# A change to a kernel

A Trainium2 kernel in raw Bass. Each change is traced through the code before it is run; then its result is given, and at the end why.

## The inputs

From the reference program:

~~~python
D_MODEL = 1024
BATCH = 1
SEQ = 256
DEPTH = 1
MOBA_HEADS = 8
MOBA_HEAD_DIM = 64
MOBA_WIDTH = MOBA_HEADS * MOBA_HEAD_DIM
MOBA_BLOCK = 256
MOBA_TOPK = 3
MOBA_QCHUNK = 16
HGRN_HEADS = 4
HGRN_EXPAND = 128
HGRN_HEAD_DIM = 128
HGRN_WIDTH = HGRN_HEADS * HGRN_EXPAND
HGRN_CHUNK = 64
IN_SIZES = (MOBA_WIDTH, MOBA_WIDTH, MOBA_WIDTH,
            HGRN_WIDTH, HGRN_WIDTH, HGRN_WIDTH, HGRN_WIDTH,
            D_MODEL, D_MODEL)
IN_COLS = sum(IN_SIZES)
PEER_HEADS = 8
PEER_NKEYS = 128
PEER_EXPERTS = PEER_NKEYS * PEER_NKEYS
PEER_KEY_DIM = 128
PEER_HALF = PEER_KEY_DIM // 2
PEER_TOPK = 16
PEER_TOKEN_CHUNK = 512
DEEPNORM_ALPHA = (2.0 * DEPTH) ** 0.25
DEEPNORM_BETA = (8.0 * DEPTH) ** -0.25
LN_EPS = 1e-5
RMS_EPS = 1e-6
kernel_name = "hybrid_moba_hgrn2_peer_deepnorm_adaln"
F32 = jnp.float32
_drawn_inputs = setup_inputs
def setup_inputs(seed: int = 0) -> dict:
    key = jax.random.key(seed)
    ks = jax.random.split(key, 20)
    D, L = D_MODEL, DEPTH
    n = jax.random.normal
    return {
        'x': n(ks[0], (BATCH, SEQ, D), F32),
        'c': n(ks[1], (BATCH, D), F32),
        'w_ada': n(ks[2], (L, D, 6 * D), F32) * (0.5 * D ** -0.5),
        'b_ada': n(ks[3], (L, 6 * D), F32) * 0.01,
        'w_in': n(ks[4], (L, D, IN_COLS), F32) * D ** -0.5,
        'w_branch_a': n(ks[5], (L, MOBA_WIDTH, D), F32) * (MOBA_WIDTH ** -0.5 * DEEPNORM_BETA),
        'w_branch_b': n(ks[6], (L, HGRN_WIDTH, D), F32) * (HGRN_WIDTH ** -0.5 * DEEPNORM_BETA),
        'w_out': n(ks[7], (L, D, D), F32) * (D ** -0.5 * DEEPNORM_BETA),
        'hgrn_lb': 1.0 + 0.1 * n(ks[8], (L + 1, HGRN_WIDTH), F32),
        'hgrn_norm_g': 1.0 + 0.01 * n(ks[9], (L, HGRN_WIDTH), F32),
        'ln1_g': 1.0 + 0.01 * n(ks[10], (L, D), F32),
        'ln1_b': 0.01 * n(ks[11], (L, D), F32),
        'peer_wq': n(ks[12], (L, D, PEER_HEADS * PEER_KEY_DIM), F32) * D ** -0.5,
        'peer_subkeys': n(ks[13], (L, PEER_HEADS, 2, PEER_NKEYS, PEER_HALF), F32) * PEER_HALF ** -0.5,
        'peer_u': n(ks[14], (L, PEER_EXPERTS, D), F32) * D ** -0.5,
        'peer_v': n(ks[15], (L, PEER_EXPERTS, D), F32) * DEEPNORM_BETA,
        'ln2_g': 1.0 + 0.01 * n(ks[16], (L, D), F32),
        'ln2_b': 0.01 * n(ks[17], (L, D), F32),
    }
def setup_inputs(seed=0):
    import zlib
    import numpy as np
    out = dict(_drawn_inputs(seed))
    spreads = {}
    factors = {'b_ada': 5.304,
     'hgrn_lb': 23.841,
     'hgrn_norm_g': 200.0,
     'ln1_g': 66.909,
     'ln1_b': 66.349,
     'ln2_g': 194.414,
     'ln2_b': 188.271,
     'w_branch_a': 2.78}
    for name, (base, spread) in spreads.items():
        noise = np.random.default_rng([zlib.crc32(name.encode()), seed]).standard_normal(out[name].shape)
        drawn = base * np.exp(spread * noise) if base else spread * noise
        out[name] = __import__('jax').numpy.asarray(drawn.astype(out[name].dtype))
    for name, factor in factors.items():
        out[name] = (out[name] * factor).astype(out[name].dtype)
    return out
~~~

## The kernel

This version passes the check below. Parts that the changes do not touch are left out, as marked.

~~~python
from contextlib import ExitStack
import concourse.bass as bass
from concourse import mybir
P = 128
F32 = mybir.dt.float32
F32R = mybir.dt.float32r
U32 = mybir.dt.uint32
I32 = mybir.dt.int32
ALU = mybir.AluOpType
ACT = mybir.ActivationFunctionType
AX = mybir.AxisListType.X
T = 256
TT = T // P
D = 1024
KC = D // P
# ... lines 16 to 20 left out
NK = 128
PH = 8
TOPK = 16
ALPHA = 2.0 ** 0.25
# ... lines 25 to 29 left out
BRANCH, WOUT, WQ, NA = 22, 26, 30, 34
NATURAL = set(range(HI, HI + 2)) | set(range(HGATE, HGATE + 2)) | set(range(VA, VA + 2)) | set(range(WOUT, WQ))
DVE_EVAC = set(range(HQ, HQ + 2)) | set(range(HGATE, HGATE + 2)) | set(range(BRANCH, WQ))
NG = NK // 2
RING = 4
FIRST = 6
# ... lines 36 to 50 left out
ADA_W, ADA_SLOTS = 1024, 4
# ... lines 52 to 55 left out
    half, k = (t % 2, t // 2) if t < 2 * KC else (2, t - 2 * KC)
    return half // 2, k, half
def used(b, h=1):
    return 2 * (b - FIRST) + h + 1
# ... lines 60 to 62 left out
def ada_at(b):
    first = 0
    out = []
    for x in range(FIRST, BRANCH + 3):
        n = 0 if x < 9 or x == 19 else 1 if x in (10, 11, 13, 20, 21, 22) else 2
        if x == b:
            out = list(range(first, min(first + n, ADA_TILES)))
        first += n
    assert first >= ADA_TILES
    return out
def layer(nc, xT_d, x_d, c_d, ada1_d, w_ada_d, b_cols_d, b_ada_d, w1_d, ws_d, lb_d, norm_g_d, ln1_g_d, ln1_b_d, ln1_cols_d,
          keys_d, u_d, v_d, ln2_g_d, ln2_b_d, x1_d, gates_d, out_d):
    with ExitStack() as ctx:
        base = nc.sbuf_base + (-nc.sbuf_base) % 64
        def sb(name, at, shape, dt=F32):
            return nc.alloc_sbuf_tensor_at(name, [P] + list(shape), dt, offset=base + 4 * at)
        def sem(name):
            return ctx.enter_context(nc.semaphore(name))
# ... lines 81 to 87 left out
        def small(name, n, dt=F32):
            at = small_at[0]
# ... lines 90 to 118 left out
        bn = small("bn", TT * 4 * 6)
        mv = small("mv", TT * 2)
        std = small("std", TT)
        rstd = small("rstd", TT)
        shift1 = small("shift1", 1)
        shift = small("shift", 1)
# ... lines 125 to 152 left out
        sig_a = sb("sig_a", AR + 17408, [KC, T])
# ... lines 154 to 165 left out
        br_a = sb("br_a", AR + 11264, [2 * T])
# ... lines 167 to 196 left out
        x1_b = sb("x1_b", E0, [TT, D])
        gt2_b = sb("gt2_b", E0 + 2048, [D])
        ln2_g = sb("ln2_g", E0 + 3072, [D])
        ln2_b = sb("ln2_b", E0 + 4096, [D])
        z2 = sb("z2", E0 + 5120, [TT, D])
# ... lines 202 to 207 left out
        pw = [bank("pw0"), bank("pw1")]
        pv = [bank("pv0"), bank("pv1")]
        px = [bank("px0"), bank("px1"), bank("px2"), bank("px3")]
# ... lines 211 to 219 left out
        piece_used = sem("piece_used")
# ... lines 221 to 237 left out
        pool_chain, dve_chain, act_chain = sem("pool_chain"), sem("dve_chain"), sem("act_chain")
# ... lines 239 to 253 left out
        gates_ready, mix_ready, m_hi_ready, m_lo_ready = (sem(s) for s in (
            "gates_ready", "mix_ready", "m_hi_ready", "m_lo_ready"))
        x_landed, keys_cleared, keys_landed = sem("x_landed"), sem("keys_cleared"), sem("keys_landed")
        var_ready, std_ready, x1_ready, x1T_done, h2f_ready = (sem(s) for s in (
            "var_ready", "std_ready", "x1_ready", "x1T_done", "h2f_ready"))
# ... lines 259 to 261 left out
        h2_hi_ready, h2_lo_ready = sem("h2_hi_ready"), sem("h2_lo_ready")
# ... lines 263 to 270 left out
        u_out, u_gated, w_gated = sem("u_out"), sem("u_gated"), sem("w_gated")
        oh_ready, oh_used, g_lower_taken, g_upper_taken = (sem(s) for s in (
            "oh_ready", "oh_used", "g_lower_taken", "g_upper_taken"))
        wsplit_hi, wsplit_lo = sem("wsplit_hi"), sem("wsplit_lo")
        end_landed, y_done = sem("end_landed"), sem("y_done")
        x1_back = sem("x1_back")
        var2_ready, std2_ready, shift_ready, zn_ready, z2_scaled = (sem(s) for s in (
            "var2_ready", "std2_ready", "shift_ready", "zn_ready", "z2_scaled"))
        z2_ready, out0_done = sem("z2_ready"), sem("out0_done")
        block = ctx.enter_context(nc.Block())
        def piece_src(m):
            if m < UP:
                return ws_d[m // 2][:, (m % 2) * 1024:(m % 2 + 1) * 1024]
            src, r = (u_d, m - UP) if m < VP else (v_d, m - VP)
            return src[r // 2][:, (r % 2) * 1024:(r % 2 + 1) * 1024]
        @block.sync
        def _(sp):
            def load_piece(m):
                if m >= RING:
                    sp.wait_ge(lo_ready, m - RING + 1)
                sp.dma_start(raw[:, m % RING], piece_src(m)).then_inc(raw_landed[m % RING], 16)
            def load_block(b):
                load_piece(2 * (b - FIRST))
                load_piece(2 * (b - FIRST) + 1)
            def load_ada1(c):
                s = c % CHUNK_SLOTS
                if c >= CHUNK_SLOTS:
                    sp.wait_ge(part_ready, c - CHUNK_SLOTS + 1)
                if 0 < c < KC - 1:
                    sp.dma_start(ada1[s][:, :, :], ada1_d[c]).then_inc(ada1_landed[s], 16)
                else:
                    sp.dma_start(ada1[s][:, 0:4], ada1_d[c][:, 0:4]).then_inc(ada1_landed[s], 16)
                    sp.dma_start(ada1[s][:, 4:8], ada1_d[c][:, 4:8]).then_inc(ada1_end_landed if c else ada1_head_landed, 16)
            def load_raw1(c):
                s = c % CHUNK_SLOTS
                if c >= CHUNK_SLOTS:
                    sp.wait_ge(lo1_ready, c - CHUNK_SLOTS + 1)
                sp.dma_start(raw1[s][:, :], w1_d[c]).then_inc(raw1_landed[s], 16)
            def load_x(c):
                sp.dma_start(xT[:, c], xT_d[c * P:(c + 1) * P]).then_inc(x_chunk_landed[c], 16)
            def load_ada(t):
                third, k, half = ada_tile(t)
                if t >= ADA_SLOTS:
                    sp.wait_ge(ada_done, t - ADA_SLOTS + 1)
# ... lines 315 to 317 left out
            sp.dma_start(c_col[:, :], c_d).then_inc(c_landed, 16)
            load_ada1(0)
            sp.dma_start(raw1[0][:, 0:FW // 2], w1_d[0][:, 0:FW // 2]).then_inc(raw1_landed[0], 16)
            load_x(0)
            sp.dma_start(raw1[0][:, FW // 2:FW], w1_d[0][:, FW // 2:FW]).then_inc(raw1_head_landed, 16)
# ... lines 323 to 330 left out
            sp.dma_start(norm_g[:, :], norm_g_d.partition_broadcast(P)).then_inc(norm_landed, 16)
            for b in range(FIRST + 2, NA):
# ... lines 333 to 335 left out
                if b == BRANCH + 2:
                    sp.wait_ge(pv_done, HEADS)
                    sp.dma_start(x_nat[:, :, :], x_d.rearrange("(a p) n -> p a n", p=P)).then_inc(x_landed, 16)
                    sp.dma_start(ln_cols[:, :], ln1_cols_d).then_inc(x_landed, 16)
                    sp.wait_ge(o_done, TT)
                    sp.dma_start(gt1[:, :], b_ada_d[0:1, 2 * D:3 * D].rearrange("a n -> (a n)").partition_broadcast(P)) \
                        .then_inc(gt1_bias_landed, 16)
                if b == WQ:
                    sp.wait_ge(keys_cleared, 1)
                    for half in range(2):
                        q = slice(half * DH, (half + 1) * DH)
                        sp.dma_start(keys[q, :, half * NK:(half + 1) * NK], keys_d[q]).then_inc(keys_landed, 16)
            def load_gates(r):
                if r >= RING:
                    sp.wait_ge(w_gated, r - RING + 1)
                sp.dma_start(g_row[:, r % RING], gates_d[r * P * P:(r + 1) * P * P].rearrange("(i t) o -> i (t o)", i=P)) \
                    .then_inc(g_landed[r % RING], 16)
            for m in range(UP, VP + NK):
                if m == VP:
                    sp.wait_ge(scattered, 16 * PH * TOPK)
                    sp.wait_ge(oh_ready, OH)
# ... lines 357 to 362 left out
                if GT2_LOAD <= r < GT2_LOAD + 4 * KC and (r - GT2_LOAD) % 4 == 0:
                    k = (r - GT2_LOAD) // 4
                    if k == 0:
                        sp.wait_ge(piece_used, VP + GT2_ROW)
                    if k >= 2:
                        sp.wait_ge(gt2_summed, k - 1)
                    sp.dma_start(ada2[k % 2][:, :], w_ada_d[k * P:(k + 1) * P, 3 * D:4 * D]).then_inc(ada2_landed[k % 2], 16)
            for half in range(2):
                q = slice(half * 512, (half + 1) * 512)
                sp.wait_ge(z2_ready, half + 1)
                sp.dma_start(out_d[P:2 * P, q], z2[:, 1, q]).then_inc(out_done, 16)
            sp.wait_ge(out_done, 32)
        @block.gpsimd
        def _(pool):
            n = [0]
            def link(ins):
                n[0] += 1
                ins.then_inc(pool_chain, 1)
                pool.wait_ge(pool_chain, n[0])
            def split_lo(m):
                pool.wait_ge(hi_ready, m + 1)
                nc.gpsimd.tensor_tensor(w_lo[:, m % RING], raw[:, m % RING], w_hi[:, m % RING].bitcast(F32), ALU.subtract) \
                    .then_inc(lo_ready, 1)
# ... lines 386 to 433 left out
            for h in range(PH):
                if h:
                    pool.wait_ge(scattered, 16 * TOPK * h)
                for k in range(TOPK):
                    nc.gpsimd.indirect_dma_start(gates_d, bass.IndirectOffsetOnAxis(ap=place[:, h, k:k + 1], axis=0),
                                                 gate[0][:, h, k:k + 1], None, compute_op=ALU.add).then_inc(scattered, 16)
            pool.wait_ge(piece_used, VP + E_ROWS)
            pool.wait_ge(x1_spilled, 16)
            pool.dma_start(x1_b[:, :, :], x1_d.rearrange("(a p) n -> p a n", p=P)).then_inc(x1_back, 16)
            pool.dma_start(ln1_g[:, :], ln1_g_d.partition_broadcast(P)).then_inc(x1_back, 16)
            pool.dma_start(ln1_b[:, :], ln1_b_d.partition_broadcast(P)).then_inc(x1_back, 16)
            pool.dma_start(gt2_b[:, :], b_ada_d[0:1, 5 * D:6 * D].rearrange("a n -> (a n)").partition_broadcast(P)) \
                .then_inc(gt2_bias_landed, 16)
            pool.dma_start(ln2_g[:, :], ln2_g_d.partition_broadcast(P)).then_inc(end_landed, 16)
            pool.dma_start(ln2_b[:, :], ln2_b_d.partition_broadcast(P)).then_inc(end_landed, 16)
            pool.wait_ge(end_landed, 32)
            for half in range(2):
                q = slice(half * 512, (half + 1) * 512)
                pool.wait_ge(zn_ready, half + 1)
                nc.gpsimd.tensor_tensor(z2[:, 0, q], z2[:, 0, q], ln2_g[:, q], ALU.mult).then_inc(z2_scaled, 1)
                pool.wait_ge(z2_scaled, 2 * half + 1)
                nc.gpsimd.tensor_tensor(z2[:, 0, q], z2[:, 0, q], ln2_b[:, q], ALU.add).then_inc(z2_scaled, 1)
                pool.wait_ge(z2_scaled, 2 * half + 2)
                pool.dma_start(out_d[0:P, q], z2[:, 0, q]).then_inc(out0_done, 16)
            pool.wait_ge(out0_done, 32)
        @block.scalar
        def _(act):
            def copy(out, in_, **kw):
                return nc.scalar.activation(out, in_, ACT.Copy, **kw)
            def split_hi(m):
                act.wait_ge(raw_landed[m % RING], 16 * (m // RING + 1))
                if m >= RING:
                    act.wait_ge(piece_used, m - RING + 1)
                copy(w_hi[:, m % RING], raw[:, m % RING]).then_inc(hi_ready, 1)
            def take_query(r):
                act.wait_ge(piece_used, used(WQ + r))
                copy(qpT[:, 2 * r:2 * r + 2], pw[r % 2][:, :].rearrange("p (c t) -> p c t", c=2)).then_inc(act_took, 1)
# ... lines 471 to 527 left out
            for b in range(FIRST + 2, NA):
# ... lines 529 to 532 left out
                act.wait_ge(piece_used, used(e))
                if VA <= e < VA + 2:
                    r = e - VA
                    copy(va[:, :, r * 256:(r + 1) * 256], pw[s][:, :].rearrange("p (a n) -> p a n", a=TT)).then_inc(act_took, 1)
# ... lines 537 to 545 left out
                for lo, dst in ((GA, sig_a), (GB, sig_b)):
                    if lo <= e < lo + 4:
                        r = e - lo
                        copy(dst[:, 2 * r:2 * r + 2], pw[s][:, :].rearrange("p (c t) -> p c t", c=2)).then_inc(act_took, 1)
# ... lines 550 to 609 left out
                if b == 23:
# ... lines 611 to 613 left out
                    last.then_inc(gates_ready, 1)
# ... lines 615 to 621 left out
                if e == WOUT + 3:
# ... lines 623 to 625 left out
                    def h2_columns(t, ks):
                        for k in ks:
# ... lines 628 to 630 left out
                    def h2_hi(t, half):
                        q = slice(half * 4, half * 4 + 4)
                        copy(a_hi[:, q, t * P:(t + 1) * P], h2f[:, q, t * P:(t + 1) * P]).then_inc(h2_hi_ready, 1)
                    root(0)
                    act.wait_ge(shift1_ready, 1)
                    for half in range(2):
                        q = slice(half * 512, (half + 1) * 512)
                        nc.scalar.activation(x1[:, 0, q], x1[:, 0, q], ACT.Identity, scale=rstd[:, 0:1], bias=shift1[:, :]) \
# ... lines 639 to 641 left out
                    h2_columns(0, (0, 1))
                    root(1)
                    h2_columns(0, (2, 3)).then_inc(h2f_act_ready, 1)
                    act.wait_ge(h2f_act_ready, 1)
# ... lines 646 to 655 stand in the diff
                    h2_hi(1, 1)
                    split_block(b)
                if WQ <= e:
                    take_query(e - WQ)
# ... lines 660 to 665 left out
            def split_w(v):
                act.wait_ge(w_gated, v + 1)
                if v >= RING:
                    act.wait_ge(piece_used, VP + v - RING + 1)
                copy(ws_hi[:, v % RING], W[:, v]).then_inc(wsplit_hi, 1)
            def take_upper(n):
                act.wait_ge(oh_used, n + 1)
                row, t = OH_AT[n] // 2 * 2, T - 4 * n - 4
                copy(W[:, row:NK, t:t + 4], px[n % 4][:, :].rearrange("p (t j) -> p j t", t=4)[:, row:NK]) \
                    .then_inc(g_upper_taken, 1)
            for g in range(NG):
# ... lines 677 to 688 left out
                act.wait_ge(piece_used, UP + 2 * g + 2)
# ... lines 690 to 706 left out
            for t in range(TT):
                act.wait_ge(var2_ready, t + 1)
                nc.scalar.activation(std[:, t:t + 1], std[:, t:t + 1], ACT.Sqrt).then_inc(std2_ready, 1)
                if t == 0:
                    act.wait_ge(shift_ready, 1)
                    for half in range(2):
                        nc.scalar.activation(z2[:, 0, half * 512:(half + 1) * 512], px[half][:, :], ACT.Identity,
                                             scale=rstd[:, 0:1], bias=shift[:, :]).then_inc(zn_ready, 1)
        @block.tensor
        def _(pe):
            def three(out, pairs, start=True, stop=True):
                for x, (lh, ll, rh, rl) in enumerate(pairs):
                    nc.tensor.matmul(out, lh, rh, start=start and x == 0, stop=False)
                    nc.tensor.matmul(out, lh, rl, start=False, stop=False)
                    last = nc.tensor.matmul(out, ll, rh, start=False, stop=stop and x == len(pairs) - 1)
                return last
            def weights(m):
                return w_hi[:, m % RING], w_lo[:, m % RING]
            def columns_piece(m, out, act_chunk=0, chunks=KC, cols=P, halves=None, x_hi=a_hi, x_lo=a_lo):
# ... lines 726 to 732 stand in the diff
                    return
                for c in range(cols // P):
                    q = slice(c * P, (c + 1) * P)
                    last = three(out[:, c * T:(c + 1) * T],
# ... lines 737 to 749 stand in the diff
                    q = slice(t * P, (t + 1) * P)
                    for h in range(2):
                        hi, lo = (w.rearrange("p (k c) -> p k c", k=KC // 2) for w in weights(2 * (b - FIRST) + h))
                        last = three(bk[:, 0:256], [(x_hi[:, 4 * h + k, q], x_lo[:, 4 * h + k, q], hi[:, k], lo[:, k])
                                                    for k in range(KC // 2)], start=h == 0, stop=h == 1)
                        if t:
                            last.then_inc(piece_used, 1)
# ... lines 757 to 773 left out
            def first_block(b, c):
                hi, lo = (w[c % 2][:, 256 * b:256 * (b + 1)] for w in (hi1, lo1))
# ... lines 776 to 888 left out
            for b in range(FIRST, NA):
                for h in range(2):
                    m = 2 * (b - FIRST) + h
                    pe.wait_ge(lo_ready, m + 1)
                    if h == 0 and b == FIRST + 1:
                        pe.wait_ge(act_took, evac_count(HF))
                    if h == 0 and b >= FIRST + 2:
                        pe.wait_ge(dve_took if b - 2 in DVE_EVAC else act_took, evac_count(b - 2))
                    if b < BRANCH and b not in NATURAL:
                        columns_piece(m, pw[b % 2][:, h * T:(h + 1) * T])
                    elif b == WQ - 1:
                        if h:
# ... lines 901 to 909 stand in the diff
                        if b < BRANCH + 2 and h == 1:
                            pe.wait_ge(act_hi, 2)
                        columns_piece(m, (pw, pv)[h][b % 2], act_chunk=HG * h, chunks=HG, cols=2 * P,
                                      x_hi=y_hi, x_lo=y_lo)
                    else:
                        if b == WQ and h == 0:
                            transposed_x1()
                        columns_piece(m, pw[b % 2][:, h * T:(h + 1) * T], halves=2 if b == WQ and h == 0 else None)
                after(b)
            def scores(n):
                t, c = divmod(n, PH // 2)
                if t == 0:
                    pe.wait_ge(act_took, evac_count(WQ + c))
# ... lines 923 to 928 left out
            def u_piece(g, e):
                m = UP + 2 * g + e
                pe.wait_ge(lo_ready, m + 1)
                if e == 0:
                    if g < 2:
                        pe.wait_ge(act_took, evac_count(WQ + 2 + g))
# ... lines 935 to 956 left out
            for g in range(NG):
                for e in range(2):
                    u_piece(g, e)
                    if 2 * g + e in OH_AT:
                        one_hots(OH_AT.index(2 * g + e))
                if g in SCORES_AFTER:
# ... lines 963 to 976 stand in the diff
                pe.wait_ge(wsplit_lo, v + 1)
            pe.wait_ge(g_lower_taken, OH)
            pe.wait_ge(g_upper_taken, OH)
            for v in range(NK - RING):
                v_ready(v)
                for t in range(TT):
                    last = v_part(v, t)
                last.then_inc(piece_used, 1)
                if v == GT2_ADD:
                    pe.wait_ge(gt2_summed, KC)
                    for half in range(2):
                        for s in range(2):
# ... lines 989 to 1001 stand in the diff
            chain = {"n": 0, "at": None}
            def link(ins):
                chain["n"] += 1
                ins.then_inc(dve_chain, 1)
                dve.wait_ge(dve_chain, chain["n"] if chain["at"] is None else chain["at"] + chain["n"])
            def mark(ins, s, value):
                ins.then_inc(s, 1)
                dve.wait_ge(s, value)
            def split_lo(m):
                dve.wait_ge(hi_ready, m + 1)
                v.tensor_tensor(w_lo[:, m % RING], raw[:, m % RING], w_hi[:, m % RING].bitcast(F32), ALU.subtract).then_inc(lo_ready, 1)
            def sum_ada(t):
                third, k, half = ada_tile(t)
                dve.wait_ge(ada_landed[t % ADA_SLOTS], 16 * (t // ADA_SLOTS + 1))
                back = 2 if third == 0 else 1
                if t >= back:
                    dve.wait_ge(ada_done, t - back + 1)
                a = acc[:, third, (half % 2) * ADA_W:(half % 2 + 1) * ADA_W]
                if k == 0:
                    ins = v.tensor_scalar(a, ada[:, t % ADA_SLOTS], sc_col[:, k:k + 1], None, ALU.mult)
                else:
                    ins = v.scalar_tensor_tensor(a, ada[:, t % ADA_SLOTS], sc_col[:, k:k + 1], a, ALU.mult, ALU.add)
                ins.then_inc(ada_done, 1)
            def split_lo1(c):
                if c == 0:
                    for h in range(2):
                        q = slice(h * FW // 2, (h + 1) * FW // 2)
                        dve.wait_ge(hi1_ready, h + 1)
                        ins = v.tensor_tensor(lo1[0][:, q], raw1[0][:, q], hi1[0][:, q].bitcast(F32), ALU.subtract)
                    ins.then_inc(lo1_ready, 1)
# ... lines 1032 to 1037 left out
            def sum_part(c, ks):
# ... lines 1039 to 1041 left out
                for k in ks:
# ... lines 1043 to 1047 left out
                    if k < 2:
                        ins = v.tensor_scalar(a, ada1[s][:, k], sc_col[:, k:k + 1], None, ALU.mult)
                    else:
# ... lines 1051 to 1054 left out
                        ins = v.scalar_tensor_tensor(a, ada1[s][:, k], sc_col[:, k:k + 1], a, ALU.mult, ALU.add)
                    if k < KC - 2:
                        ins.then_inc(sum_chain, 1)
                    if k == KC - 1:
                        ins.then_inc(part_ready, 1)
            def h_lo(c):
                dve.wait_ge(h_hi_ready, c + 1)
                v.tensor_tensor(a_lo[:, c], xT[:, c], a_hi[:, c].bitcast(F32), ALU.subtract).then_inc(h_lo_ready, 1)
# ... lines 1063 to 1073 left out
            early, late = range(4), range(4, KC)
            sum_part(0, early)
            dve.wait_ge(small_landed, 16)
            v.tensor_scalar(b_cols[:, :].rearrange("p (k s) -> p k s", s=2)[:, :, 1],
                            b_cols[:, :].rearrange("p (k s) -> p k s", s=2)[:, :, 1], 1.0, None, ALU.add).then_inc(b_cols_ready, 1)
            sum_part(0, late)
            split_lo1(0)
            for c in range(KC):
# ... lines 1082 to 1084 left out
                if c + 1 < KC:
                    sum_part(c + 1, late)
# ... lines 1087 to 1089 left out
            for b in range(FIRST, NA):
                h = b - 13
                if 0 <= h < HEADS:
# ... lines 1093 to 1096 left out
                    if h >= 2:
                        dve.wait_ge(pT_done, h - 1)
                    link(v.scalar_tensor_tensor(prob[:, x], dist[:, :], -(2.0 ** (-8.0 * (h + 1) / HEADS)), px[0][:, 0:3 * P],
                                                ALU.mult, ALU.add))
# ... lines 1101 to 1112 stand in the diff
                        dve.wait_ge(sig_done, r + 1)
                        v.tensor_tensor(qh[:, q], acc_bank(HQ + r)[:, :], qh[:, q], ALU.mult).then_inc(dve_took, 1)
                if HGATE <= e < HGATE + 2:
                    r = e - HGATE
                    dve.wait_ge(sig_done, r + 3)
                    d = sgh[:, :, r * 256:(r + 1) * 256]
                    v.tensor_tensor(d, pw[s][:, :].rearrange("p (a n) -> p a n", a=TT), d, ALU.mult).then_inc(dve_took, 1)
                if b == FIRST + 1:
                    dve.wait_ge(act_took, evac_count(HF + 1))
                    dve.wait_ge(first_done, FIRST)
                    for c in range(HG):
                        q = slice(c * T, (c + 1) * T)
                        last = v.tensor_scalar(lf[:, q], lf[:, q], om_lb[:, c:c + 1], lb_col[:, c:c + 1], ALU.mult, ALU.add)
                    link(last)
                    v.tensor_scalar(kh[:, :], lf[:, :], -1.0, 1.0, ALU.mult, ALU.add).then_inc(f_ready, 1)
                if b == 8:
                    dve.wait_ge(lf_ready, 1)
                    dve.wait_ge(consts, 5)
                    link(v.tensor_tensor_scan(bcum[:, :], scan_m[:, :], lf[:, :], 0.0, ALU.mult, ALU.add))
                    bc = bcum[:, :].rearrange("p (n c) -> p n c", c=CH)
                    full = [P, HG * NCH, CH]
                    v.tensor_tensor(q_e[:, :].rearrange("p (n c) -> p n c", c=CH), bc,
                                    bc[:, :, CH // 2:CH // 2 + 1].broadcast_to(full), ALU.subtract).then_inc(d_ready, 1)
                    v.tensor_tensor(k_l[:, :].rearrange("p (n c) -> p n c", c=CH),
                                    bc[:, :, CH - 1:CH].broadcast_to(full), bc, ALU.subtract).then_inc(d_ready, 1)
# ... lines 1138 to 1155 left out
                if b == 19:
# ... lines 1157 to 1161 left out
                    link(v.tensor_reduce(sumsq[:, :], qh[:, :].rearrange("p (g d) -> p g d", d=P), AX, ALU.add))
                    v.tensor_scalar(sumsq[:, :], sumsq[:, :], 1.0 / P, RMS_EPS, ALU.mult, ALU.add).then_inc(ss_ready, 1)
# ... lines 1164 to 1171 left out
                if b == 19:
                    dve.wait_ge(rms_ready, 1)
                    link(v.reciprocal(rms_i[:, :], rms[:, :]))
                    dve.wait_ge(norm_landed, 16)
                    ov = o_nat[:, :, :].rearrange("p a (h d) -> p (a h) d", d=P)
# ... lines 1177 to 1184 stand in the diff
                        q = slice(t * P, (t + 1) * P)
                        last = v.tensor_tensor(y_lo[:, 4:8, q], src[:, :].rearrange("p (h t) -> p h t", h=HG),
                                               y_hi[:, 4:8, q].bitcast(F32), ALU.subtract)
                    last.then_inc(act_lo, 1)
                if b == 22:
                    dve.wait_ge(act_hi, 2)
                    v.tensor_tensor(y_lo[:, 0:4], yaT[:, :, :], y_hi[:, 0:4].bitcast(F32), ALU.subtract).then_inc(act_lo, 1)
# ... lines 1192 to 1202 stand in the diff
                    if r < 3:
                        split_lo(2 * (b - FIRST) + 1)
                    dve.wait_ge(m_hi_ready, r + 1)
                    mark(v.tensor_tensor(m_lo[:, q].rearrange("p c t -> p (c t)"), mix[:, :],
# ... lines 1207 to 1212 stand in the diff
                    v.tensor_tensor(gt1[:, 0:512], px[0][:, :], gt1[:, 0:512], ALU.add)
                    mark(v.tensor_tensor(gt1[:, 512:1024], px[1][:, :], gt1[:, 512:1024], ALU.add), gt1_ready, 1)
                if WOUT <= e < WQ - 1:
                    r = e - WOUT
                    q = slice(r * 256, (r + 1) * 256)
                    dve.wait_ge(piece_used, used(e))
                    if r == 0:
                        dve.wait_ge(x_landed, 32)
                    ins = v.tensor_tensor(x1[:, :, q], pw[s][:, :].rearrange("p (a n) -> p a n", a=TT),
                                          gt1[:, q].unsqueeze(1).broadcast_to([P, TT, 256]), ALU.mult)
                    mark(ins, dve_took, evac_count(e))
                    for t in range(TT):
                        last = v.scalar_tensor_tensor(x1[:, t, q], x_nat[:, t, q], ALPHA, x1[:, t, q], ALU.mult, ALU.add)
                    link(last)
                    for t in range(TT):
                        last = v.bn_stats(bn[:, (4 * t + r) * 6:(4 * t + r + 1) * 6], x1[:, t, q])
                    if r == 1:
                        dve.wait_ge(mod2_done, 1)
                        v.tensor_tensor(mod2[:, 0:KC], px[2][:, 0:KC], ln_cols[:, 2 * KC:3 * KC], ALU.add)
                        link(v.scalar_tensor_tensor(mod2[:, KC:2 * KC], px[2][:, KC:2 * KC], 1.0, ln_cols[:, 3 * KC:4 * KC],
                                                    ALU.add, ALU.add))
                        link(v.tensor_tensor(sb_cols[:, :], ln_cols[:, 0:KC], mod2[:, KC:2 * KC], ALU.mult))
                        v.tensor_tensor(mod2[:, 0:KC], mod2[:, 0:KC], sb_cols[:, :], ALU.add)
                        v.tensor_tensor(mod2[:, KC:2 * KC], mod2[:, KC:2 * KC], ln_cols[:, KC:2 * KC], ALU.mult).then_inc(mod2_ln_ready, 1)
                if e == WQ - 1:
                    q = slice(3 * 256, 4 * 256)
                    def tile(t):
                        dve.wait_ge(tile0_done if t == 0 else piece_used, 1 if t == 0 else used(e))
                        ins = v.tensor_tensor(x1[:, t, q], (pw, pv)[t][s][:, 0:256], gt1[:, q], ALU.mult)
                        if t:
                            mark(ins, dve_took, evac_count(e))
                        else:
                            link(ins)
                        link(v.scalar_tensor_tensor(x1[:, t, q], x_nat[:, t, q], ALPHA, x1[:, t, q], ALU.mult, ALU.add))
                        link(v.bn_stats(bn[:, (4 * t + 3) * 6:(4 * t + 4) * 6], x1[:, t, q]))
                        link(v.bn_aggr(mv[:, 2 * t:2 * t + 2], bn[:, 24 * t:24 * t + 24]))
                        v.tensor_scalar(std[:, t:t + 1], mv[:, 2 * t + 1:2 * t + 2], LN_EPS, None, ALU.add).then_inc(var_ready, 1)
                    def inverse(t):
                        dve.wait_ge(std_ready, t + 1)
# ... lines 1252 to 1258 stand in the diff
                    inverse(0)
                    v.scalar_tensor_tensor(shift1[:, :], mv[:, 0:1], -1.0, rstd[:, 0:1], ALU.mult, ALU.mult).then_inc(shift1_ready, 1)
                    tile(1)
                    inverse(1)
                    for half in range(2):
                        n = slice(half * 512, (half + 1) * 512)
                        v.tensor_scalar(x1[:, 1, n], x1[:, 1, n], mv[:, 2:3], rstd[:, 1:2], ALU.subtract, ALU.mult) \
                            .then_inc(xn_ready[1], 1)
                    dve.wait_ge(mod2_ln_ready, 1)
                    h2_lo(0, 0)
                    dve.wait_ge(x1T_done, 3)
                    for k in range(4):
# ... lines 1271 to 1278 stand in the diff
            v.tensor_copy(iota_p, iota[:, :])
            iota16 = pv[0][:, 0:TOPK]
            def go(ins):
                chain["n"] += 1
                ins.then_inc(dve_chain, 1)
# ... lines 1284 to 1288 left out
            def upper_half(i):
# ... lines 1290 to 1292 left out
                at["first"] = [go(v.max(top_v[:, a, 0:8], s[a])) for a in range(2)]
                need(at["first"][0])
                v.max_index(top_i[:, 0, 0:8], top_v[:, 0, 0:8], s[0])
                at["cut"] = go(v.match_replace(s_cut[:, 0], top_v[:, 0, 0:8], s[0], NEG))
# ... lines 1297 to 1323 left out
            def next_eight(i):
# ... lines 1325 to 1330 left out
                halves = go(v.tensor_single_scalar(pos2[:, 1], pos[:, :], TOPK - 1, op=ALU.bitwise_and))
# ... lines 1332 to 1342 left out
                at["last"] = go(v.tensor_reduce(ij[i // PH][:, :, i % PH], eq[:, :, :, :], AX, ALU.add))
            at = {}
# ... lines 1345 to 1393 left out
            for i in range(PH, TT * PH):
                for n, step in enumerate(steps):
                    split_lo(m)
# ... lines 1397 to 1406 left out
            def split_w(r):
                dve.wait_ge(wsplit_hi, r + 1)
                if r >= RING:
# ... lines 1410 to 1415 stand in the diff
                if p == OH_AT[0] - 3:
                    one_hots(0)
                    one_hots(1)
                if p in OH_AT:
                    n = OH_AT.index(p)
# ... lines 1421 to 1432 stand in the diff
            gate_w(RING)
            for r in range(RING, NK):
                if r + 1 < NK:
                    gate_w(r + 1)
                split_lo(VP + r)
                split_w(r)
                if GT2_SUM <= r < GT2_SUM + 4 * KC and (r - GT2_SUM) % 4 == 0:
# ... lines 1440 to 1442 left out
                    if k < 2:
                        ins = v.tensor_scalar(a[:, :], ada2[k % 2][:, :], sc_col[:, k:k + 1], None, ALU.mult)
                    else:
                        dve.wait_ge(gt2_summed, k - 1)
                        ins = v.scalar_tensor_tensor(a[:, :], ada2[k % 2][:, :], sc_col[:, k:k + 1], a[:, :], ALU.mult, ALU.add)
                    ins.then_inc(gt2_summed, 1)
                if r == GT2_ADD + 4:
                    dve.wait_ge(gt2_done, 1)
                    dve.wait_ge(gt2_bias_landed, 16)
                    for half in range(2):
                        q = slice(half * 512, (half + 1) * 512)
                        ins = v.tensor_tensor(gt2_b[:, q], pw[half][:, :], gt2_b[:, q], ALU.add)
                    ins.then_inc(gt2_added, 1)
                    dve.wait_ge(gt2_added, 1)
                if r == E_ROWS + 16:
                    dve.wait_ge(x1_back, 48)
                    for t in range(TT):
                        last = v.tensor_tensor(x1_b[:, t], x1_b[:, t], ln1_g[:, :], ALU.mult)
                    link(last)
                    for t in range(TT):
# ... lines 1463 to 1487 stand in the diff
                v.scalar_tensor_tensor(z2[:, 1, q], y[:, :], rstd[:, 1:2], ln2_b[:, q], ALU.mult, ALU.add).then_inc(z2_ready, 1)
def kernel(**inputs):
    import numpy as np
    import concourse.bacc as bacc
    from concourse.bass_utils import run_bass_kernel_spmd
    a = {k: np.asarray(x) for k, x in inputs.items()}
    def columns(w):
# ... lines 1495 to 1501 left out
    qa, ka, va, hq, hf, hi, hg, ga, gb = np.split(w_in, cuts, axis=1)
    br = [a[k][0].reshape(HG, P, 4, 256).transpose(2, 1, 0, 3).reshape(4, P, 1, 1024) for k in ("w_branch_a", "w_branch_b")]
    w1 = np.concatenate([hf, hq, hi], axis=1).reshape(KC, P, FW)
# ... lines 1505 to 1508 left out
    u = a["peer_u"][0].reshape(P, NG, 2, KC, P).transpose(1, 4, 2, 3, 0).reshape(NG, P, 2048)
# ... lines 1510 to 1529 left out
~~~

## The check

Each version is built for the chip and then run in the instruction-level simulator with its race detector on. The run must end, and the outputs must be finite and agree with the reference within bounds. A version can fail by a data race, a semaphore race, a deadlock, NaN or inf, wrong values, a read of memory that it has not written, or a refusal by the build. The simulator fills memory that was never written with NaN and refuses most reads of bytes that still belong to an earlier tile.

## Change 1, to the kernel above

~~~diff
--- before.py
+++ after.py
@@ -646,10 +646,10 @@
                     h2_hi(0, 0)
                     act.wait_ge(x1T_done, 2)
                     h2_columns(0, range(4, 8)).then_inc(h2f_act_ready, 1)
+                    act.wait_ge(h2f_ready, 1)
+                    h2_hi(1, 0)
                     act.wait_ge(h2f_act_ready, 2)
                     h2_hi(0, 1)
-                    act.wait_ge(h2f_ready, 1)
-                    h2_hi(1, 0)
                     act.wait_ge(x1T_done, 4)
                     h2_columns(1, range(4, 8)).then_inc(h2f_act_ready, 1)
                     act.wait_ge(h2f_act_ready, 3)
@@ -726,7 +726,7 @@
                 hi, lo = (w.rearrange("p (k c) -> p k c", k=chunks) for w in weights(m))
                 if halves is not None:
                     for half in range(2):
-                        pe.wait_ge(h2_lo_ready, halves + half + 1)
+                        pe.wait_ge(h2_lo_ready, 2 * half + 2)
                         last = three(out, [(hi[:, k], lo[:, k], a_hi[:, k], a_lo[:, k])
                                            for k in range(half * KC // 2, (half + 1) * KC // 2)], start=half == 0, stop=half == 1)
                     last.then_inc(piece_used, 1)
@@ -737,13 +737,16 @@
                                  [(hi[:, k, q], lo[:, k, q], x_hi[:, act_chunk + k], x_lo[:, act_chunk + k])
                                   for k in range(chunks)])
                 last.then_inc(piece_used, 1)
-            def rows_piece(b, h, x_hi, x_lo):
+            def rows_piece(b, h, x_hi, x_lo, late=False):
                 hi, lo = (w.rearrange("p (k c) -> p k c", k=KC // 2) for w in weights(2 * (b - FIRST) + h))
                 for t in range(TT):
                     q = slice(t * P, (t + 1) * P)
-                    last = three(pw[b % 2][:, t * T:(t + 1) * T],
-                                 [(x_hi[:, 4 * h + k, q], x_lo[:, 4 * h + k, q], hi[:, k], lo[:, k])
-                                  for k in range(KC // 2)], start=h == 0 and t == 0, stop=h == 1 and t == 1)
+                    for ks in (range(2), range(2, 4)):
+                        if late and t == 0 and ks[0]:
+                            pe.wait_ge(m_lo_ready, 4)
+                        last = three(pw[b % 2][:, t * T:(t + 1) * T],
+                                     [(x_hi[:, 4 * h + k, q], x_lo[:, 4 * h + k, q], hi[:, k], lo[:, k]) for k in ks],
+                                     start=h == 0 and t == 0 and ks[0] == 0, stop=h == 1 and t == 1 and ks[0] == 2)
                 last.then_inc(piece_used, 1)
             def rows_block(b, x_hi, x_lo):
                 for t, bk in enumerate((pw[b % 2], pv[b % 2])):
@@ -901,9 +904,9 @@
                             rows_block(b, m_hi, m_lo)
                     elif b in NATURAL:
                         if b == WOUT:
-                            pe.wait_ge(m_lo_ready, 2 * h + 2)
+                            pe.wait_ge(m_lo_ready, 2 + h)
                         x_hi, x_lo = (a_hi, a_lo) if b < BRANCH else (m_hi, m_lo)
-                        rows_piece(b, h, x_hi, x_lo)
+                        rows_piece(b, h, x_hi, x_lo, late=b == WOUT and h == 1)
                     elif b < WOUT:
                         if b == BRANCH and h == 0:
                             pe.wait_ge(act_lo, 2)
@@ -963,14 +966,16 @@
                     scores(4 + SCORES_AFTER.index(g))
                 if g == INDEX_AFTER:
                     transposed()
-            def v_part(v, t, halves=(0, 1)):
+            def v_part(v, t, halves=(0, 1), cols=slice(0, 512)):
                 m = VP + v
                 hi, lo = weights(m)
                 q = slice(t * P, (t + 1) * P)
                 for x, (l, r) in enumerate(((ws_hi, hi), (ws_hi, lo), (ws_lo, hi))):
                     for half in halves:
-                        last = nc.tensor.matmul(px[2 * t + half][:, :], l[:, v % RING, q], r[:, half * 512:(half + 1) * 512],
-                                                start=v == 0 and x == 0, stop=v == NK - 1 and x == 2)
+                        last = nc.tensor.matmul(px[2 * t + half][:, cols], l[:, v % RING, q],
+                                                r[:, half * 512 + cols.start:half * 512 + cols.stop],
+                                                start=v == 0 and x == 0,
+                                                stop=v == NK - 1 and x == 2 and cols.stop == 512)
                 return last
             def v_ready(v):
                 pe.wait_ge(lo_ready, VP + v + 1)
@@ -989,13 +994,19 @@
                             last = nc.tensor.matmul(pw[half][:, :], ones_pp[:, :], gt2_acc[s][:, half * 512:(half + 1) * 512],
                                                     start=s == 0, stop=s == 1)
                     last.then_inc(gt2_done, 1)
-            for t in range(TT):
-                for half in range(2):
-                    for v in range(NK - RING, NK):
-                        if t == 0 and half == 0:
-                            v_ready(v)
-                        last = v_part(v, t, (half,))
-                    last.then_inc(y_done, 1)
+            for v in range(NK - RING, NK - 1):
+                v_ready(v)
+                v_part(v, 0)
+            v_ready(NK - 1)
+            for half in range(2):
+                v_part(NK - 1, 0, (half,)).then_inc(y_done, 1)
+            for v in range(NK - RING, NK):
+                last = v_part(v, 1, (0,))
+            last.then_inc(y_done, 1)
+            for q in range(2):
+                for v in range(NK - RING, NK):
+                    last = v_part(v, 1, (1,), slice(q * 256, (q + 1) * 256))
+                last.then_inc(y_done, 1)
         @block.vector
         def _(dve):
             v = nc.vector
@@ -1101,12 +1112,17 @@
                     v.reduce_max(rmax[:, 2 * x:2 * x + 1], prob[:, x, 0:P], AX)
                     link(v.reduce_max(rmax[:, 2 * x + 1:2 * x + 2], prob[:, x, P:3 * P], AX))
                     mark(v.tensor_scalar(rmax[:, 2 * x:2 * x + 2], rmax[:, 2 * x:2 * x + 2], -1.0, None, ALU.mult), s_max, h + 1)
+                e = b - 2
+                s = e % 2
+                if BRANCH <= e < BRANCH + 4:
+                    q = slice(2 * (e - BRANCH), 2 * (e - BRANCH) + 2)
+                    dve.wait_ge(gates_ready, 1)
+                    dve.wait_ge(piece_used, used(e, 0))
+                    v.tensor_tensor(br_a[:, :], pw[s][:, :], sig_a[:, q].rearrange("p c t -> p (c t)"), ALU.mult)
                 if b != WQ + 1:
                     split_lo(2 * (b - FIRST))
-                    if not BRANCH <= b - 2 < BRANCH + 4:
+                    if not BRANCH <= e < BRANCH + 4 and b != WQ:
                         split_lo(2 * (b - FIRST) + 1)
-                e = b - 2
-                s = e % 2
                 if b == FIRST + 1:
                     for r in range(2):
                         q = slice(r * 512, (r + 1) * 512)
@@ -1177,8 +1193,6 @@
                     link(v.tensor_tensor(ov, ov, rms_i[:, :].unsqueeze(2).broadcast_to([P, TT * HG, P]), ALU.mult))
                     link(v.tensor_tensor(o_nat[:, :, :], o_nat[:, :, :], norm_g[:, :].unsqueeze(1).broadcast_to([P, TT, HG * P]), ALU.mult))
                     v.tensor_tensor(o_nat[:, :, :], o_nat[:, :, :], sgh[:, :, :], ALU.mult).then_inc(yb_ready, 1)
-                for t in ada_at(b):
-                    sum_ada(t)
                 if b == 21:
                     dve.wait_ge(act_hi, 1)
                     for t, src in enumerate((pv[1], px[3])):
@@ -1192,11 +1206,9 @@
                 if BRANCH <= e < BRANCH + 4:
                     r = e - BRANCH
                     q = slice(2 * r, 2 * r + 2)
-                    dve.wait_ge(gates_ready, 1)
                     dve.wait_ge(piece_used, used(e))
                     if r >= 1:
                         dve.wait_ge(m_hi_ready, r)
-                    v.tensor_tensor(br_a[:, :], pw[s][:, :], sig_a[:, q].rearrange("p c t -> p (c t)"), ALU.mult)
                     ins = v.tensor_tensor(br_b[:, :], pv[s][:, :], sig_b[:, q].rearrange("p c t -> p (c t)"), ALU.mult)
                     mark(ins, dve_took, evac_count(e))
                     mark(v.tensor_tensor(mix[:, :], br_a[:, :], br_b[:, :], ALU.add), mix_ready, r + 1)
@@ -1207,6 +1219,8 @@
                                          m_hi[:, q].rearrange("p c t -> p (c t)").bitcast(F32), ALU.subtract), m_lo_ready, r + 1)
                     if r == 3:
                         split_lo(2 * (b - FIRST) + 1)
+                for t in ada_at(b):
+                    sum_ada(t)
                 if b == WOUT + 1:
                     dve.wait_ge(gt1_done, 1)
                     dve.wait_ge(gt1_bias_landed, 16)
@@ -1252,7 +1266,7 @@
                         link(v.reciprocal(rstd[:, t:t + 1], std[:, t:t + 1]))
                     def h2_lo(t, half):
                         k = slice(half * 4, half * 4 + 4)
-                        dve.wait_ge(h2_hi_ready, 2 * t + half + 1)
+                        dve.wait_ge(h2_hi_ready, 2 * half + t + 1)
                         v.tensor_tensor(a_lo[:, k, t * P:(t + 1) * P], h2f[:, k, t * P:(t + 1) * P],
                                         a_hi[:, k, t * P:(t + 1) * P].bitcast(F32), ALU.subtract).then_inc(h2_lo_ready, 1)
                     tile(0)
@@ -1271,8 +1285,9 @@
                         ins = v.tensor_scalar(h2f[:, k, P:T], px[2][:, k * P:(k + 1) * P],
                                               mod2[:, KC + k:KC + k + 1], mod2[:, k:k + 1], ALU.mult, ALU.add)
                     ins.then_inc(h2f_ready, 1)
+                    h2_lo(1, 0)
+                    split_lo(2 * (WQ - FIRST) + 1)
                     h2_lo(0, 1)
-                    h2_lo(1, 0)
                     h2_lo(1, 1)
                     split_lo(2 * (b - FIRST))
                     split_lo(2 * (b - FIRST) + 1)
@@ -1410,6 +1425,9 @@
                     dve.wait_ge(piece_used, VP + r - RING + 1)
                 v.tensor_tensor(ws_lo[:, r % RING], W[:, r], ws_hi[:, r % RING].bitcast(F32), ALU.subtract).then_inc(wsplit_lo, 1)
             for p in range(m - UP - 3, 2 * NG):
+                if p == 2 * NG - 1:
+                    for r in range(RING):
+                        split_w(r)
                 split_lo(UP + p + 3)
                 if p == NORMAL_AT:
                     normal(1)
@@ -1421,12 +1439,9 @@
                     take_lower(n)
                     if n + 2 < OH:
                         one_hots(n + 2)
-                if p == 2 * NG - 2:
+                if p == 2 * NG - 3:
                     for r in range(RING):
                         gate_w(r)
-                if p == 2 * NG - 1:
-                    for r in range(RING):
-                        split_w(r)
                 if p % 2 and p // 2 >= GA_U:
                     gate_u(p // 2)
             split_lo(VP + 3)
@@ -1463,25 +1478,29 @@
                         last = v.tensor_tensor(x1_b[:, t], x1_b[:, t], ln1_b[:, :], ALU.add)
                     link(last)
             dve.wait_ge(end_landed, 32)
-            def residual(t, half):
-                y, q = px[2 * t + half], slice(half * 512, (half + 1) * 512)
-                dve.wait_ge(y_done, 2 * t + half + 1)
-                link(v.tensor_tensor(y[:, :], y[:, :], gt2_b[:, q], ALU.mult))
-                link(v.scalar_tensor_tensor(y[:, :], x1_b[:, t, q], ALPHA, y[:, :], ALU.mult, ALU.add))
-                i = (2 * t + half) * 6
-                return v.bn_stats(bn[:, i:i + 6], y[:, :])
-            def deviation(t):
-                link(v.bn_aggr(mv[:, 2 * t:2 * t + 2], bn[:, 12 * t:12 * t + 12]))
+            def residual(n, t, cols):
+                y = px[2 * t + cols.start // 512][:, cols.start % 512:(cols.stop - 1) % 512 + 1]
+                dve.wait_ge(y_done, n + 1)
+                link(v.tensor_tensor(y, y, gt2_b[:, cols], ALU.mult))
+                link(v.scalar_tensor_tensor(y, x1_b[:, t, cols], ALPHA, y, ALU.mult, ALU.add))
+                for q in range(0, cols.stop - cols.start, 512 if t == 0 else 256):
+                    ins = v.bn_stats(bn[:, at["bn"]:at["bn"] + 6], y[:, q:q + (512 if t == 0 else 256)])
+                    at["bn"] += 6
+                return ins
+            at["bn"] = 0
+            def deviation(t, stats):
+                link(v.bn_aggr(mv[:, 2 * t:2 * t + 2], stats))
                 v.tensor_scalar(std[:, t:t + 1], mv[:, 2 * t + 1:2 * t + 2], LN_EPS, None, ALU.add).then_inc(var2_ready, 1)
                 dve.wait_ge(std2_ready, t + 1)
                 link(v.reciprocal(rstd[:, t:t + 1], std[:, t:t + 1]))
-            residual(0, 0)
-            link(residual(0, 1))
-            deviation(0)
+            residual(0, 0, slice(0, 512))
+            link(residual(1, 0, slice(512, 1024)))
+            deviation(0, bn[:, 0:12])
             v.scalar_tensor_tensor(shift[:, :], mv[:, 0:1], -1.0, rstd[:, 0:1], ALU.mult, ALU.mult).then_inc(shift_ready, 1)
-            residual(1, 0)
-            link(residual(1, 1))
-            deviation(1)
+            residual(2, 1, slice(0, 512))
+            residual(3, 1, slice(512, 768))
+            link(residual(4, 1, slice(768, 1024)))
+            deviation(1, bn[:, 12:36])
             for half in range(2):
                 y, q = px[2 + half], slice(half * 512, (half + 1) * 512)
                 link(v.scalar_tensor_tensor(y[:, :], y[:, :], mv[:, 2:3], ln2_g[:, q], ALU.subtract, ALU.mult))
~~~

### Trace

1. Hunks in order.
   - ACT: `h2_hi(1, 0)` moves before `h2_hi(0, 1)` (a_hi, h2f, h2_hi_ready).
   - PE `columns_piece`: h2_lo_ready waits become 2 and 4.
   - PE `rows_piece`: split into two k-pairs, with a late m_lo_ready wait.
   - PE call site: WOUT waits become 2 + h.
   - PE `v_part`: gains `cols`.
   - PE tail: reordered, with five y_done increments instead of four (px0 to px3).
   - DVE: br_a moves ahead of the splits, and `split_lo` of WQ's second piece is deferred.
   - DVE: `sum_ada` moves below the branch block.
   - DVE: h2_lo numbering and order change.
   - DVE: `split_w` and `gate_w` move earlier in the p loop.
   - DVE: `residual`/`deviation` are rewritten (bn, px, y_done).

2. Do the h2 counts name the right data? ACT now increments h2_hi_ready in the order (0,0)=1, (1,0)=2, (0,1)=3, (1,1)=4. DVE waits `2 * half + t + 1`, which gives 1, 2, 3, 4 for the same pairs. `h2_hi(1, 0)` reads h2f chunks 0..3 of token tile 1, written by DVE, behind `act.wait_ge(h2f_ready, 1)`. `h2_hi(0, 1)` keeps its h2f_act_ready wait of 2. DVE reaches h2f_ready after h2_lo(0,0), which needs only count 1, and x1T_done 3, so the earlier ACT wait makes no printed cycle.

3. h2_lo order is (0,0), (1,0), (0,1), (1,1). PE half 0 waits 2 and reads chunks 0..3 of both token tiles; half 1 waits 4 and reads chunks 4..7. Both match.

4. Deferred split: WQ=30, so pieces 48 and 49. DVE at b=30 makes only 48 (lo_ready 49). At b=31 the top is skipped, and the e==29 block makes 49, then 50 and 51. The order stays monotone. PE block 30 h=0 needs only lo_ready 49. ACT's hi for piece 49 needs piece_used 46, already reached by block 28. SP's load of 53 waits lo_ready 50, and nothing before the deferred split needs piece 53. No cycle.

5. `rows_piece` at WOUT: h=0 reads chunks 0..3, produced by r=0,1, and waits 2. h=1 first pair reads chunks 4,5 (r=2) and waits 3; the second pair reads 6,7 and waits 4 at t=0. At t=1 everything is present. The start flag stays on only the very first matmul of pw; t=1 columns find cleared bits and overwrite, as the Trainium skill's PSUM page describes for disjoint columns. Stop lands on the same last matmul.

6. br_a early: for e=22 the wait is used(22,0)=33, and h=0 writes pw[0], so the read bank is complete while PE writes pv[0], another bank. For e=23 it is 35 and for e=25 it is 39. Piece 38 needs lo_ready 39 from b=25, earlier than b=27. Overwriting br_a at r≥1 follows the mix add, whose `mark(..., mix_ready, r + 1)` waited. PE's next write of pw waits dve_took, raised by the later br_b instruction in DVE's strict FIFO. The layout of what shares AR+11264 with br_a is left out.

7. `sum_ada` later: tiles are 18 at b=21, 19 at b=22, 20 and 21 at b=23, 22 and 23 at b=24. SP's largest ada wait is ada_done 20, tile 19, so the b=23 and b=24 moves cannot hold a load. The b=21 and b=22 moves pass act_hi 1 and 2; their producers are unprinted, and no printed wait there leads back to ada_done.

8. `split_w` before split_lo(VP+2) at p=127: could ACT's wsplit_hi need that split? ACT's split_hi(VP+4) needs piece_used VP+1, hence wsplit_lo, so split_w precedes it. Raw piece VP+3 needs lo_ready VP, reached at p=124. No cycle. `gate_w` at p=125 depends on OH_AT and load_gates placement, which are left out.

9. PE tail. Pieces 124..126 run on px0 and px1, then 127 raises y_done 1 (px0) and 2 (px1). Then px2 over 124..127 gives 3. Every piece was made ready before t=1, and no slot is refilled. Now px3: q=0 writes columns 0:256 for v=124..127 and raises y_done 4; q=1 then writes `px[2 * t + half][:, cols]` = px3 columns 256:512, raising 5 only at its end.

10. What does DVE do at y_done 4? `residual(3, 1, slice(512, 768))` forms y = px[3][:, 0:256] and waits `y_done, n + 1` = 4. Its tensor_tensor reads and writes that half, then scalar_tensor_tensor and bn_stats follow. PE's twelve q=1 matmuls target columns 256:512 of the same 2 KiB bank, on all 128 partitions. Is there an edge between them? PE waits on nothing from DVE after y_done 4, and DVE waits for 5 only in residual(4). So nothing orders them. The PSUM page says TensorE write against VectorE access on one bank × quadrant collides even at disjoint columns. The former code gave one count per whole bank, so no such pair existed. DVE may reach residual(3) late, since it has three longer residuals and a deviation first, but that is timing, not an order.

11. Does the rest of the tail hold? bn offsets: 0:6, 6:12, then 12:24, 24:30, 30:36; `bn[:, 12:36]` is four equal groups of 256 and bn has 48 columns. Slices for 768:1024 give 256:512. `at` exists as a dict. ACT reads px0 and px1 after shift_ready, with PE on other banks. Final z2 reads of px3 follow y_done 5.

12. Weighing: the counts and values close. The one pair left open is PE's q=1 matmuls on px3 against DVE's residual(3) on px3, an unordered bank conflict on every run of the program text. Whether the detector judges by bank or only by bytes leaves some doubt, as do the hidden OH_AT and br_a layouts. The forecast is a race on PSUM bank px3.

Verdict before the run: it fails with a data race (chance of passing: 32 in 100).

### Result

The version failed with a data race.

~~~text
PsumBankConflict: PSUM bank conflict (core 0): DVE READ(px3) and the earlier PE WRITE(px3) both use PSUM bank 7, partitions 0-31, and nothing orders them: the earlier instruction is PE instruction #6609 and engine DVE is only synchronized with PE instructions through #6597.
Prior Instruction I-10903 :  PE Matmult out=[dt.float32@px3_set+256:[[512, 128], [1, 256]]] in=[dt.float32r@w_hi_50_set+3840:[[4096, 128], [1, 256]], dt.float32r@ws_lo_164_set+896:[[1024, 128], [1, 128]]] start_tensor_calc=False stop_tensor_calc=True tile_size=(128, 128) tile_position=(0, 0)  update:S[y_done]++1
Current Instruction I-13902 : DVE TensorTensor wait:S[y_done]>=4 out=[dt.float32@px3_set:[[512, 128], [1, 256]]] in=[dt.float32@px3_set:[[512, 128], [1, 256]], dt.float32@gt2_b_168_set+512:[[1024, 128], [1, 256]]] op=AluOpType.mult  update:S[dve_chain]++1
~~~

## Trying a fix

Step 10 found it: `y_done` 4 releases the DVE TensorTensor on px3 columns 0:256, ordered only through PE #6597. PE #6609 ends the twelve q=1 matmuls on columns 256:512, same bank 7. The fourth count must follow both column halves.

~~~diff
--- before.py
+++ after.py
@@ -1007,5 +1007,5 @@
                 for v in range(NK - RING, NK):
                     last = v_part(v, 1, (1,), slice(q * 256, (q + 1) * 256))
-                last.then_inc(y_done, 1)
+            last.then_inc(y_done, 1)
         @block.vector
         def _(dve):
@@ -1500,5 +1500,5 @@
             residual(2, 1, slice(0, 512))
             residual(3, 1, slice(512, 768))
-            link(residual(4, 1, slice(768, 1024)))
+            link(residual(3, 1, slice(768, 1024)))
             deviation(1, bn[:, 12:36])
             for half in range(2):
~~~

The fourth and last increment now sits on the final px3 matmul, so both px3 residuals start after every PE write to bank 7. Both wait for 4, which is the total PE raises, so no wait is left short. Counts 1 to 3 keep their banks. The bn offsets advance by `at["bn"]`, not by n, and stay 24 and 30. What remains is a value error or a tail race that the stop hid. Chance of passing: 91 in 100.

The patched version passed the check.

The pass confirms that a fourth `y_done` increment after both column ranges of px3 orders bank 7; the patched version was not run on a chip. The patch cures the fault with the order that the bank needs. It gives up the early start of `residual(3, 1, slice(512, 768))` under PE's second range, so the column split no longer lets DVE begin sooner.

## Why change 1 failed

The deciding rule is in the Trainium skill's PSUM page and in the message: two engines on one bank and quadrant must be ordered, even at disjoint columns. Before the change, the increment for px3 followed matmuls over the whole bank. By that page, accesses that overlap in time raise `PSUM_COLLISION` (status 1004) and colliding reads mostly return wrong data, so a run on a chip can come out wrong. Whether DVE arrives there within the twelve matmuls was not measured.

The trace in hindsight. The forecast before the run was right, and step 10 decided it. The doubt in step 12, whether the detector judges "by bank or only by bytes", is settled: it judges by bank and partitions, not by bytes. The left-out lines that the trace named, the br_a layout in step 6, the act_hi producers in step 7 and the `OH_AT` and `load_gates` placement in step 8, did not carry the verdict. The patched version keeps all those earlier moves and passed the check with them.

To carry over. When a change splits one PSUM bank's accumulation into column ranges with a semaphore increment each, check whether another engine starts on the first range while TensorE still writes the rest. Disjoint columns do not separate them: any two accesses from different engines to one bank × quadrant, reads included, need an order between them. A count raised after the last write to the bank is one way to give it.
